# A change to a kernel

A Trainium2 kernel in Tile. Each change is traced through the code before it is run; then its result is given, and at the end why.

## The inputs

From the reference program:

~~~python
D_MODEL = 1024
BATCH = 1
SEQ = 1024
DEPTH = 1
GRID_W = 64
CTX_LEN = 256
D_MIX = D_MODEL
HEAD_DIM = 64
RW_W = D_MIX // 4
RW_H = RW_W // HEAD_DIM
RW_DH = HEAD_DIM
RW_LW = 64
RW_LA = 64
RW_LG = 128
NA_W = D_MIX // 2
NA_H = NA_W // HEAD_DIM
NA_KR = 8
NA_KC = 16
SC_W = D_MIX - RW_W - NA_W
SC_K = 3
PEER_H = 8
PEER_NKEYS = 128
PEER_N = PEER_NKEYS * PEER_NKEYS
PEER_DQ = 256
PEER_TOPK = 16
PEER_CHUNK = 128
NORM_EPS = 1e-6
GN_EPS = 64e-5
NEG_INF = -1e30
IN_SPLITS = (RW_W, RW_W, RW_W, 2 * RW_LW, 2 * RW_LA, RW_LG, NA_W, NA_W, NA_W, SC_W, SC_W, SC_W)
D_IN = sum(IN_SPLITS)
kernel_name = 'hybrid_rwkv7_natten_shortconv_peer_dit'
_drawn_inputs = setup_inputs
def setup_inputs(seed: int = 0) -> dict:
    key = jax.random.key(seed)
    keys = iter(jax.random.split(key, 32))
    nrm = lambda shape, std: std * jax.random.normal(next(keys), shape, jnp.float32)
    L, D = DEPTH, D_MODEL
    return {
        'x': nrm((BATCH, SEQ, D), 1.0),
        'c': nrm((BATCH, D), 1.0),
        'ctx': nrm((BATCH, CTX_LEN, D), 1.0),
        'c_ctx': nrm((D,), 1.0),
        'ada_w': nrm((L, D, 6 * D), 0.5 * D ** -0.5),
        'ada_b': nrm((L, 6 * D), 0.02),
        'norm1_g': 1.0 + nrm((L, D), 0.02),
        'norm2_g': 1.0 + nrm((L, D), 0.02),
        'w_in': nrm((L, D, D_IN), D ** -0.5),
        'rw_w0': jnp.linspace(-5.0, 1.0, RW_W, dtype=jnp.float32) + nrm((L, 2, RW_W), 0.1),
        'rw_w_up': nrm((L, 2, RW_LW, RW_W), 0.5 * RW_LW ** -0.5),
        'rw_a0': nrm((L, 2, RW_W), 0.1),
        'rw_a_up': nrm((L, 2, RW_LA, RW_W), 0.5 * RW_LA ** -0.5),
        'rw_g_up': nrm((L, RW_LG, RW_W), RW_LG ** -0.5),
        'rw_k_k': 0.85 + nrm((L, RW_W), 0.05),
        'rw_k_a': 1.0 + nrm((L, RW_W), 0.05),
        'rw_r_k': nrm((L, RW_H, RW_DH), 0.1),
        'rw_lnx_g': 1.0 + nrm((L, RW_W), 0.02),
        'na_rpb': nrm((L, NA_H, 2 * NA_KR - 1, 2 * NA_KC - 1), 0.1),
        'sc_conv_w': nrm((L, SC_K, SC_W), SC_K ** -0.5),
        'w_out': nrm((L, D_MIX, D), D_MIX ** -0.5),
        'peer_q_w': nrm((L, D, PEER_H * PEER_DQ), D ** -0.5),
        'peer_sub_keys': nrm((L, PEER_H, 2, PEER_NKEYS, PEER_DQ // 2), (PEER_DQ // 2) ** -0.5),
        'peer_u': nrm((L, PEER_N, D), D ** -0.5),
        'peer_v': nrm((L, PEER_N, D), PEER_TOPK ** -0.5),
        'final_g': 1.0 + nrm((D,), 0.02),
    }
def setup_inputs(seed=0):
    import zlib
    import numpy as np
    out = dict(_drawn_inputs(seed))
    spreads = {}
    factors = {'ctx': 2.719,
     'ada_b': 2.822,
     'norm1_g': 6.633,
     'norm2_g': 64.0,
     'rw_w_up': 64.0,
     'rw_a0': 64.0,
     'rw_a_up': 14.946,
     'rw_k_k': 64.0,
     'rw_k_a': 64.0,
     'rw_lnx_g': 64.0,
     'na_rpb': 64.0,
     'final_g': 7.633,
     'c_ctx': 3.387,
     'rw_w0': 8.0,
     'peer_q_w': 3.221,
     'peer_sub_keys': 3.247,
     'peer_u': 3.934,
     'peer_v': 3.206}
    for name, (base, spread) in spreads.items():
        noise = np.random.default_rng([zlib.crc32(name.encode()), seed]).standard_normal(out[name].shape)
        drawn = base * np.exp(spread * noise) if base else spread * noise
        out[name] = jnp.asarray(drawn.astype(out[name].dtype))
    for name, factor in factors.items():
        out[name] = (out[name] * factor).astype(out[name].dtype)
    return out
~~~

## The kernel

This version passes the check below. Parts that the changes do not touch are left out, as marked.

~~~python
# ... lines 1 to 3 stand in the diff
import concourse.tile as tile
from concourse import mybir
from concourse._compat import with_exitstack
F32 = mybir.dt.float32
F32R = mybir.dt.float32r
BF16 = mybir.dt.bfloat16
I32 = mybir.dt.int32
U32 = mybir.dt.uint32
AF = mybir.ActivationFunctionType
OP = mybir.AluOpType
AX = mybir.AxisListType
P = 128
D = 1024
KD = D // P
TC = 256
TL = 1024
T = TC + TL
TBLK = ((0, 256), (256, 512), (768, 512))
LBLK = ((256, 512), (768, 512))
NCH = T // 64
E05 = float(np.exp(np.float32(-0.5)))
(C_ID, C_ONE, C_BD) = range(3)
(C_S0, C_I0, C_S1, C_I1, C_L16, C_L32, C_STK, C_M16, C_X0, C_X1) = range(10)
NCST = 13
# ... lines 28 to 37 stand in the diff
    dbg = dbg or {}
    def tap(name, ap):
        if name in dbg:
            nc.sync.dma_start(dbg[name], ap)
    def pool(name, bufs=1, side="left"):
        return tc.tile_pool(name=name, bufs=bufs, side=side, reuse_waits="tile")
    def ppool(name):
        return tc.tile_pool(name=name, bufs=1, space=bass.MemoryType.PSUM, reuse_waits="tile")
    const = ctx.enter_context(pool("const"))
    dram = ctx.enter_context(tc.tile_pool(name="dram", bufs=1, space=bass.MemoryType.DRAM))
# ... lines 48 to 51 left out
    d_k = dram.tile([P, 2, T], F32, name="d_k")
    d_kk = dram.tile([P, 2, T], F32, name="d_kk")
    d_r = dram.tile([P, 2, TL], F32, name="d_r")
    d_lw = dram.tile([P, T], F32, name="d_lw")
    d_la = dram.tile([P, T], F32, name="d_la")
    d_gt = dram.tile([P, 2, TL], F32, name="d_gt")
    d_v = dram.tile([T, 256], F32, name="d_v")
    d_q = dram.tile([P, 4, TL], F32, name="d_q")
    d_kn = dram.tile([P, 4, T], F32, name="d_kn")
    d_vn = dram.tile([T, 512], F32, name="d_vn")
    d_y = dram.tile([P, KD, TL], F32, name="d_y")
    d_ys = dram.tile([P, 2, 16, 64], F32, name="d_ys")
    d_x1 = dram.tile([TL, D], F32, name="d_x1")
    d_h2 = dram.tile([NG, D], F32, name="d_h2")
    d_u = dram.tile([P, 2, TL], F32, name="d_u")
    d_zb = dram.tile([P, 2, TL], F32, name="d_zb")
    d_h = dram.tile([P, KD, T], F32, name="d_h")
    d_sc = dram.tile([8, P, 16, P], F32, name="d_sc")
    d_ge = dram.tile([P * P, TD], F32, name="d_ge")
    d_g = dram.tile([P * P, TD], F32, name="d_g")
    st_w = ExitStack()
    wst = st_w.enter_context(pool("wst", 2, "right"))
# ... lines 74 to 81 stand in the diff
    n1g = cload("n1g", [P, KD], A["norm1_g"])
    xts = []
    for t0, n in TBLK:
        xts.append(sq.tile([P, KD, n], F32, name=f"xt{t0}", bufs=1))
    nc.sync.dma_start(xts[0], A["xT"][:, :, 0:TC])
    modT = const.tile([P, 48, 2], F32, name="modT")
# ... lines 88 to 95 left out
    def rsqrt(pl, dst, ms, n, eps, scale, tag, get=None):
        get = get or (lambda nm: pl.tile([P, n], F32, tag=nm, name=nm, bufs=1))
# ... lines 98 to 101 left out
        nc.vector.scalar_tensor_tensor(t, ms, eps / scale, t, op0=OP.add, op1=OP.mult)
        nc.vector.scalar_tensor_tensor(t, t, -0.5 * scale, y, op0=OP.mult, op1=OP.mult)
        nc.vector.scalar_tensor_tensor(dst, y, 1.5, t, op0=OP.mult, op1=OP.add)
# ... lines 105 to 111 left out
    nc.vector.tensor_scalar(scc, scc, 0.5, 0.5, op0=OP.mult, op1=OP.add)
    nc.vector.tensor_mul(scc, scc, cc)
    st_p = ExitStack()
    pw1 = st_p.enter_context(ppool("pw1"))
    NBANK = {"ra": 2, "rb": 2, "ch": 1, "pj": 3}
# ... lines 117 to 119 left out
    NWB = 2
    def new_h(blk, i):
        for nm in ("hbh", "hbl"):
            HB[nm] = [wst.tile([P, 512], F32R, tag=f"{nm}{k}", name=f"{nm}{k}_{blk[0]}{i}", bufs=1) for k in range(KD)]
    def split_h(k, x_, n):
        h1 = HB["hbh"][k][:, :n]
        nc.scalar.copy(h1, x_)
        nc.gpsimd.tensor_tensor(HB["hbl"][k][:, :n], x_, h1.bitcast(F32), op=OP.subtract)
    def load_h(t0, n, i):
        new_h((t0, n), i)
        for k2 in range(KD // 2):
            hf = wst.tile([P, 2, 512], F32, tag="w", name=f"hf{k2}_{t0}{i}", bufs=NWB)[:, :, :n]
# ... lines 132 to 134 left out
    def load_w(m):
        w = wst.tile([P, KD, P], F32, tag="w", name=f"w{m}", bufs=NWB)
        nc.sync.dma_start(w, A["w_in"][:, m])
        return w
    def split_w(w, name):
        wh = wst.tile([P, KD, P], F32R, tag="wh", name=f"wh{name}", bufs=2)
        nc.scalar.copy(wh, w)
        wl = wst.tile([P, KD, P], F32R, tag="wl", name=f"wl{name}", bufs=2)
        nc.gpsimd.tensor_tensor(wl, w, wh.bitcast(F32), op=OP.subtract)
        return wh, wl
    def sumsq(b):
        n = TBLK[b][1]
        ps = bank(f"ss{b}", "pj")[:, :n]
        for k in range(KD):
            x2 = sq.tile([P, 512], F32, tag="x2", name=f"x2_{b}{k}", bufs=3)[:, :n]
# ... lines 150 to 156 stand in the diff
        return c_
    def ada_rows(pl, m, scbs, bufs):
        w = pl.tile([P, 2, D], F32, tag="awT", name=f"awT{m}", bufs=bufs)
        i = m if m < 8 else m - 8
        nc.sync.dma_start(w, A["ada_wT"][i:i + 2].rearrange("a p d -> p a d"))
        for a in range(2):
            for j, scb in enumerate(scbs):
# ... lines 164 to 170 stand in the diff
        ps = bank(f"ada{m}", "ra")
        for j in range(2):
            for k in range(KD):
                nc.tensor.matmul(ps[:, 2 * j:2 * j + 2], w[:, j, k, :], scc[:, k, :],
                                 start=k == 0, stop=k == KD - 1)
        nc.vector.tensor_add(modT[:, m:m + 2, :], ps[:, :4].rearrange("p (a b) -> p a b", a=2),
                             ab[:, m:m + 2].unsqueeze(2).to_broadcast([P, 2, 2]))
        ada_rows(sq, m - 8, scbs, 4)
    nc.vector.tensor_add(modT[:, 0:8, :], modT[:, 0:8, :], ab[:, 0:8].unsqueeze(2).to_broadcast([P, 8, 2]))
    sc1 = const.tile([P, KD, 2], F32, name="sc1")
    nc.vector.scalar_tensor_tensor(sc1, modT[:, 8:16, :], 1.0,
                                   n1g.unsqueeze(2).to_broadcast([P, KD, 2]), op0=OP.add, op1=OP.mult)
    def normed(b):
        (t0, n), j, x_ = TBLK[b], int(b == 0), xts[b]
        r_ = sq.tile([P, n], F32, name=f"rst{b}", bufs=1)
        rsqrt(sq, r_, ss[b], n, 1e-6, 1.0 / D, f"rn{n}")
        for k in range(KD):
            nc.vector.tensor_mul(x_[:, k, :], x_[:, k, :], r_)
            nc.scalar.activation(x_[:, k, :], x_[:, k, :], AF.Identity, bias=modT[:, k, j:j + 1], scale=sc1[:, k, j:j + 1])
# ... lines 190 to 195 left out
    for b in (1, 2):
        nc.sync.dma_start(xts[b], A["xT"][:, :, TBLK[b][0]:TBLK[b][0] + 512])
        ss.append(sumsq(b))
    n2g = cload("n2g", [P, KD], A["norm2_g"])
    w0t = cload("w0t", [P, 4], A["rw_w0"])
    a0t = cload("a0t", [P, 4], A["rw_a0"])
    kkt = cload("kkt", [P, 2], A["rw_k_k"])
    kat = cload("kat", [P, 2], A["rw_k_a"])
    rkt = cload("rkt", [P, 2], A["rw_r_k"])
    lnx = cload("lnx", [P, 2, 64], A["rw_lnx_g"])
    cvw = cload("cvw", [P, 2, 3], A["sc_conv_w"])
    gup = cload("gup", [P, 256], A["rw_g_up"])
# ... lines 208 to 210 left out
    st_n.close()
    def proj(m, blk, evac):
        wh, wl = split_w(wpre.pop(0) if wpre else load_w(m), m)
        t0, n = blk
        ps = bank(f"pj{m}_{t0}", "pj")
# ... lines 216 to 218 left out
    def stg(name):
        return wst.tile([P, 512], F32, tag="stg", name=name, bufs=4)
    def spill(dst, off=0, func=None, scale=1.0):
        def f(ps, t0, n):
# ... lines 223 to 227 left out
            nc.scalar.dma_start(dst[:, t0 - off:t0 - off + n], s)
        return f
    def spill_tok(dst, c0):
        def f(ps, t0, n):
            s = stg(f"st{t0}")[:, :n]
            nc.scalar.copy(s, ps)
            pt = bank(f"ptk{c0}{t0}", "pj")
# ... lines 235 to 237 left out
            nc.scalar.copy(s2, pt[:, :n])
            nc.scalar.dma_start(dst[t0:t0 + n, c0:c0 + P].rearrange("(j p) c -> p j c", p=P),
                              s2.rearrange("p (j c) -> p j c", c=P))
        return f
    def kev(h):
        def f(ps, t0, n):
            s = stg(f"ks{h}{t0}")[:, :n]
            nc.scalar.copy(s, ps)
# ... lines 246 to 248 left out
            pn = bank(f"kn{h}{t0}", "pj")
            nc.tensor.matmul(pn[:, :n], onbd, s2, start=True, stop=True)
            rs = stg(f"kr{h}{t0}")[:, :n]
            rsqrt(wst, rs, pn[:, :n], n, 1e-12, 1.0, f"kn{n}", stg)
            nc.vector.scalar_tensor_tensor(rs, s, kkt[:, h:h + 1], rs, op0=OP.mult, op1=OP.mult)
            nc.sync.dma_start(d_kk[:, h, t0:t0 + n], rs)
        return f
    def gev(ps, t0, n):
        s = stg(f"sg{t0}")
        nc.scalar.activation(s, ps, AF.Tanh, scale=0.5)
        nc.vector.tensor_scalar(s, s, 0.5, 0.5, op0=OP.mult, op1=OP.add)
        for h in range(2):
            pg = bank(f"pg{h}{t0}", "pj")
            nc.tensor.matmul(pg, gup[:, h * P:(h + 1) * P], s, start=True, stop=True)
            s2 = stg(f"gt{h}{t0}")
            nc.scalar.copy(s2, pg)
            nc.scalar.dma_start(d_gt[:, h, t0 - TC:t0 - TC + n], s2)
    def rwkv_inputs(blk):
        proj(6, blk, spill(d_lw, func=AF.Tanh))
        proj(7, blk, spill(d_la))
        for h in range(2):
            proj(2 + h, blk, kev(h))
            proj(4 + h, blk, spill_tok(d_v, h * P))
        if blk[0]:
# ... lines 273 to 283 stand in the diff
                zc = stg(f"zc{i}{blk[0]}")
                proj(23 + i, blk, lambda ps, t0, n, zc=zc: nc.scalar.copy(zc, ps))
                def uev(ps, t0, n, i=i, zc=zc):
                    nc.vector.tensor_mul(zc, ps, zc)
                    nc.sync.dma_start(d_u[:, i, t0 - TC:t0 - TC + n], zc)
                proj(25 + i, blk, uev)
                proj(21 + i, blk, spill(d_zb[:, i, :], TC))
    rwkv_inputs(TBLK[0])
    st_c = ExitStack()
    cw = st_c.enter_context(pool("cw"))
    cst = cw.tile([P, NCST - 3, P], F32, name="cst")
    nc.sync.dma_start(cst, A["cst"][:, 3:, :])
# ... lines 296 to 299 left out
    nc.sync.dma_start(wup, A["rw_w_up"])
    nc.sync.dma_start(aup, A["rw_a_up"])
# ... lines 302 to 314 left out
    st_g = ExitStack()
    gp = st_g.enter_context(pool("gp"))
# ... lines 317 to 330 left out
    def b2(ap):
# ... lines 332 to 335 left out
    def batch(step, d):
        g = 0 if step == 0 else (step if d == 0 else 5 - step)
        c0, t0, lat = 4 * g, 256 * g, g > 0
# ... lines 339 to 350 left out
        for h in range(2):
            ci = 2 * d + h
            def gt(name, shape, bufs=1, h=h):
                return gp.tile(shape, F32, tag=name, name=f"{name}_{step}{d}{h}", bufs=bufs)
# ... lines 355 to 365 left out
            if last:
                rb = rot("kx", [P, 4, P], 1)
                bps = bank(f"bo{g}{h}", "ra")
                for a in range(2):
                    q_ = slice(64 * a, 64 * a + 64)
                    nc.vector.scalar_tensor_tensor(rb[q_, :, q_], v4(rc)[q_], rkt[q_, h:h + 1], kr_[q_], op0=OP.mult, op1=OP.mult)
                for u in range(4):
                    nc.tensor.matmul(bps[:, 2 * u:2 * u + 2], rb[:, u, :], ones[:, 0:2], start=True, stop=True)
                nc.vector.tensor_mul(bon[:, h], vS, bps[:, 0:8:2].unsqueeze(2).to_broadcast([P, 4, 64]))
            pw = bank(f"wr{step}{ci}", "ra")
            nc.tensor.matmul(pw[:, :256], wup[:, ci, :], lwt[:, 0, :], start=True, stop=True)
            nc.tensor.matmul(pw[:, 256:], aup[:, ci, :], lwt[:, 1, :], start=True, stop=True)
            th, q, at = gt("th", [P, 256]), gt("q", [P, 256]), gt("at", [P, 256])
            x2, x4 = gt("x2", [P, 256]), gt("x4", [P, 256])
            first = nc.scalar.activation(th, pw[:, :256], AF.Tanh, bias=hb[:, ci:ci + 1], scale=0.5)
            for _ in range(2 if step else 0):
                zs = P * TD // 32
# ... lines 383 to 388 left out
            nc.vector.tensor_scalar(th, th, -0.25 * E05, -0.25 * E05, op0=OP.mult, op1=OP.add)
# ... lines 390 to 394 left out
            nc.vector.scalar_tensor_tensor(x2, x2, 1.0, x4, op0=OP.add, op1=OP.mult)
            nc.vector.scalar_tensor_tensor(x2, th, 1.0, x2, op0=OP.add, op1=OP.mult)
            nc.scalar.activation(th, q, AF.Square, bias=1.0)
            nc.scalar.activation(x4, q, AF.Square, bias=1.0, scale=-1.0)
            de, di = gt("de", [P, 4, 65]), gt("di", [P, 4, 65])
# ... lines 400 to 402 left out
            nc.vector.tensor_scalar(at, at, 0.5, 0.5, op0=OP.mult, op1=OP.add)
            at = v4(at)
            pe, pi = gt("pe", [P, 4, 65]), gt("pi", [P, 4, 65])
            sl = slice(None, None, 1 if d == 0 else -1)
            fl = lambda t_: t_.rearrange("p c t -> p (c t)")[:, sl]
            nc.vector.tensor_tensor_scan(fl(pe), fl(de), d1, 0.0, OP.mult, OP.add)
            nc.vector.tensor_tensor_scan(fl(pi), fl(di), d1, 0.0, OP.mult, OP.add)
            inc, exc, inv = pe[:, :, 1 - d:65 - d], pe[:, :, d:64 + d], pi[:, :, 1 - d:65 - d]
            tot = pe[:, :, 64:65] if d == 0 else pe[:, :, 0:1]
            nb, kd = v4(gt("x2", [P, 256])), v4(gt("x4", [P, 256]))
# ... lines 413 to 419 stand in the diff
            nc.gpsimd.tensor_mul(krd[:, :, 0, :], stk4, tot.to_broadcast([P, 4, 64]))
            bb, kb, kx = (rot(n_, [P, 4, P], 1) for n_ in ("bb", "kb", "kx"))
            for a in range(2):
                ps_, cs_ = slice(64 * a, 64 * a + 64), slice(64 * a, 64 * a + 64)
                nc.gpsimd.tensor_mul(bb[ps_, :, cs_], nb[ps_], inv[ps_])
                nc.gpsimd.tensor_mul(kb[ps_, :, cs_], kd[ps_], inv[ps_])
                nc.scalar.copy(kx[ps_, :, cs_], krd[ps_, :, 2, :])
            totb = tot.to_broadcast([P, 4, P])
            bh, kh = gt("bh", [P, 4, P], 2), gt("bh", [P, 4, P], 2)
            nc.gpsimd.tensor_mul(bh, bb, totb)
            nc.gpsimd.tensor_mul(kh, kb, totb)
            p1, p2 = bank(f"p1_{step}{ci}", "ra"), bank(f"p2_{step}{ci}", "ra")
            o_ = 0 if lat else 64
            for lhs, pp_ in ((bb, p1), (kb, p2)):
                for u in range(4):
                    r_ = krd[:, u, 1:3, :].rearrange("p a b -> p (a b)")[:, o_:]
# ... lines 436 to 441 left out
            E, lk = gt("E", [P, 4, P], 3), gt("lk", [P, 4, P])
            bn, gk = gt("bn", [P, 4, 256], 4), gt("gk", [P, 4, P], 4)
            def msk(dst, src, m):
                nc.vector.tensor_mul(bdv(dst), src.unsqueeze(2).to_broadcast([P, 4, 2, 64]), m)
            ex = v4(gt("q", [P, 256]))
            nc.vector.tensor_mul(ex, p1v[:, :, 1, :], cst[:, C_X0 if d == 0 else C_X1, 0:64].unsqueeze(1).to_broadcast([P, 4, 64]))
            nc.vector.tensor_reduce(E16[:, 4 * h:4 * h + 4, :], ex.rearrange("p u (b c) -> p u c b", c=16), op=OP.add, axis=AX.X)
# ... lines 449 to 453 left out
            kt = gt("kt", [P, 4, P], 4)
            rx = gt("rx", [P, 4, 192], 3)
            for src, dst in ((kx, rx[:, :, 0:P]), (bh, bn[:, :, 0:P]), (kh, kt)):
                ps = bank(f"tr_{step}{ci}", "ra")
                for u in range(4):
                    nc.tensor.transpose(ps[:, u * P:(u + 1) * P], src[:, u, :], ident)
                nc.scalar.copy(dst, ps.rearrange("p (c b) -> p c b", c=4))
            ps = bank(f"lkv_{step}{ci}", "ra")
            for u in range(4):
                nc.tensor.matmul(ps[:, u * 64:(u + 1) * 64], lk[:, u, :], vS[:, u, :], start=True, stop=True)
            nc.scalar.copy(rx[:, :, P:], ps[:, :256].rearrange("p (c b) -> p c b", c=4))
            S[h] = dict(E=E, bn=bn, gk=gk, kt=kt, rx=rx, krd=krd, vS=vS, gt=gt)
# ... lines 466 to 472 left out
        for h in range(2):
            s, ci = S[h], 2 * d + h
            gt = s["gt"]
# ... lines 476 to 556 left out
        if not last:
            nc.scalar.copy(y, src)
# ... lines 559 to 564 left out
        if "ysum" in dbg:
            nc.sync.dma_start(dbg["ysum"][:, :, c0 - 4:c0, :], y)
        st_ = gp.tile([P, 4, 8], F32, tag="st", name=f"st{g}", bufs=1)
        mu, va, rs = st_[:, 0, :], st_[:, 1, :], st_[:, 2, :]
        nc.vector.tensor_reduce(mu.rearrange("p (h c) -> p h c", h=2), y, op=OP.add, axis=AX.X)
# ... lines 570 to 574 left out
        nc.vector.tensor_reduce(va, y2, op=OP.add, axis=AX.X)
# ... lines 576 to 578 left out
        for h in range(2):
# ... lines 580 to 583 left out
            ps = bank(f"yo{h}{g}", "rb")
# ... lines 585 to 587 left out
        nc.sync.dma_start(d_y[:, 0:2, tl:tl + 256], gs)
# ... lines 589 to 593 left out
    load_h(*TBLK[2], 0)
    rwkv_inputs(TBLK[2])
    batch(1, 1)
    for step in range(2, 5):
        for d in range(2):
# ... lines 599 to 610 stand in the diff
            nc.vector.memset(u[:, 0:1], 0.0)
            nc.vector.memset(u[:, TL + 1:TL + 2], 0.0)
            nc.sync.dma_start(u[:, 1:TL + 1], d_u[:, i, :])
            nc.sync.dma_start(zb, d_zb[:, i, :])
            s_ = cvp.tile([P, TL], F32, tag="cs", name=f"cs{i}")
            nc.vector.tensor_scalar_mul(s_, u[:, 0:TL], cvw[:, i, 0:1])
            for j in (1, 2):
# ... lines 618 to 653 stand in the diff
            for i, qb in enumerate(qbs):
# ... lines 655 to 668 stand in the diff
                pw = bank(f"pw{hd}{qb}", tags[0])
                nc.tensor.matmul(pw[:, :n1], q_, kh[:, kw:kw + n1], start=True, stop=False)
                nc.tensor.matmul(pw[:, :n1], q_, kl[:, kw:kw + n1], start=False, stop=True)
                pc = bank(f"pc{hd}{qb}", tags[0])
                for c0, kc in ((0, 0), (256, kw + n1)):
                    nc.tensor.matmul(pc[:, c0:c0 + 256], q_, kh[:, kc:kc + 256], start=True, stop=False)
                    nc.tensor.matmul(pc[:, c0:c0 + 256], q_, kl[:, kc:kc + 256], start=False, stop=True)
                nc.vector.tensor_tensor_reduce(s[:, 256:256 + n1], pw[:, :n1], bi[:, :n1], 1.0, NEG, OP.add, OP.max, m2[:, 0:1])
                nc.vector.tensor_reduce(m2[:, 1:2], pc[:, :256], op=OP.max, axis=AX.X)
                nc.vector.tensor_tensor_reduce(s[:, 256 + n1:nt], pc[:, 256:], bi[:, n1:], 1.0, m2[:, 0:1], OP.add, OP.max, m2[:, 2:3])
                nc.vector.tensor_scalar(m2[:, 3:4], m2[:, 1:2], m2[:, 2:3], -1.0, op0=OP.max, op1=OP.mult)
                nc.scalar.activation(s[:, 0:256], pc[:, :256], AF.Exp, bias=m2[:, 3:4], accum_out=m2[:, 4:5])
                nc.scalar.activation(s[:, 256:nt], s[:, 256:nt], AF.Exp, bias=m2[:, 3:4], accum_out=m2[:, 5:6])
# ... lines 682 to 688 stand in the diff
                    for j in range(jn):
                        nc.tensor.transpose(ps[:, j * P:(j + 1) * P], s[:, (j0 + j) * P:(j0 + j + 1) * P], ident)
                    dst = pT[:, j0:j0 + jn, :].rearrange("p a b -> p (a b)")
                    if j0 == 0:
                        nc.scalar.copy(dst, ps[:, :jn * P])
                    else:
# ... lines 695 to 701 stand in the diff
        for i, qb in enumerate(qbs):
            ps = bank(f"yt{qb}", tags[1])
            for f in range(4):
                nc.tensor.transpose(ps[:, f * P:(f + 1) * P], yns[i][:, f * P:(f + 1) * P], ident)
            yt = na.tile([P, 4, P], F32, tag="yt", name=f"yt{qb}", bufs=1)
# ... lines 707 to 712 stand in the diff
        nt = n // P
        def split_w2(src, name):
            w = tp_.tile([P, KD, P], F32, tag="w", name=f"v{name}", bufs=2)
            nc.sync.dma_start(w, src)
            wh = tp_.tile([P, KD, P], F32R, tag="wh", name=f"vh{name}", bufs=2)
            nc.scalar.copy(wh, w)
            wl = tp_.tile([P, KD, P], F32R, tag="wl", name=f"vl{name}", bufs=2)
            nc.gpsimd.tensor_tensor(wl, w, wh.bitcast(F32), op=OP.subtract)
            return wh, wl
        ah = tp_.tile([P, KD, 384], F32R, tag="ah", name=f"ah{gi}")[:, :, :n]
        al = tp_.tile([P, KD, 384], F32R, tag="al", name=f"al{gi}")[:, :, :n]
        x1 = tp_.tile([P, KD, 384], F32, tag="x1", name=f"x1_{gi}")[:, :, :n]
        for k in range(KD):
            nc.sync.dma_start(x1[:, k, :], A["xT"][:, k, TC + f0:TC + f0 + n])
            yk = tp_.tile([P, 384], F32, tag="yk", name=f"yk{gi}{k}", bufs=2)[:, :n]
            nc.sync.dma_start(yk, d_y[:, k, f0:f0 + n])
            nc.scalar.copy(ah[:, k, :], yk)
            nc.vector.tensor_tensor(al[:, k, :], yk, ah[:, k, :].bitcast(F32), op=OP.subtract)
        for m in range(KD):
            wh, wl = split_w2(A["w_out"][:, m], f"o{gi}{m}")
            ps = bank(f"o{gi}{m}", "rb")[:, :n]
            for k in range(KD):
# ... lines 735 to 741 stand in the diff
                    for j in range(4):
                        nc.tensor.transpose(ps[:, j * P:(j + 1) * P], x1[:, q * 4 + j, tt * P:(tt + 1) * P], ident)
                    xr = tp_.tile([P, 512], F32, tag="xr", name=f"xr{gi}{tt}{q}", bufs=2)
                    nc.scalar.copy(xr, ps)
                    nc.scalar.dma_start(dst[t0 + tt * P:t0 + (tt + 1) * P, q * 512:(q + 1) * 512], xr)
        pq = bank(f"s2{gi}", "ra")[:, :n]
        for k in range(KD):
# ... lines 749 to 760 stand in the diff
            nc.vector.tensor_mul(x1[:, k, :], x1[:, k, :], r2)
# ... lines 762 to 769 stand in the diff
            for k in range(KD):
                mm3(ps, (wh[:, k, :], wl[:, k, :]), (ah[:, k, :], al[:, k, :]), k == 0, k == KD - 1)
            keys = tp_.tile([P, P], F32, tag="keys", name=f"keys{gi}{hp2}", bufs=2)
            nc.sync.dma_start(keys, A["keysT"][hp2])
            qh = tp_.tile([P, 384], F32, tag="qh", name=f"qh{gi}{hp2}", bufs=2)[:, :n]
            nc.scalar.copy(qh, ps)
            ps = bank(f"sc{gi}{hp2}", "ra")
            for tt in range(nt):
                nc.tensor.matmul(ps[:, tt * P:(tt + 1) * P], qh[:, tt * P:(tt + 1) * P], keys, start=True, stop=True)
            so = tp_.tile([P, 384], F32, tag="so", name=f"so{gi}{hp2}", bufs=2)[:, :n]
            nc.scalar.copy(so, ps[:, :n])
            nc.scalar.dma_start(d_sc[f0 // P:f0 // P + nt, :, hp2, :].rearrange("t p n -> p t n"),
                                so.rearrange("p (t n) -> p t n", n=P))
            yield
    def topk(tt):
        sct = tk.tile([P, 16, P], F32, tag="sc", name=f"sc{tt}", bufs=2)
        nc.sync.dma_start(sct, d_sc[tt])
        tv = tk.tile([P, 16, 16], F32, tag="tv", name=f"tv{tt}")
        ti = tk.tile([P, 16, 16], U32, tag="ti", name=f"ti{tt}")
        for hp2 in range(16):
# ... lines 790 to 795 left out
            yield
        tf = tk.tile([P, 8, 2, 16], BF16, tag="tf", name=f"tf{tt}")
        nc.scalar.copy(tf.rearrange("p a b c -> p (a b c)"), ti.rearrange("p a b -> p (a b)"))
        tvv = tv.rearrange("p (h s) n -> p h s n", s=2)
        a_, b_ = tvv[:, :, 0, :], tvv[:, :, 1, :]
        cand = tk.tile([P, 8, 50], F32, tag="cand", name=f"cand{tt}")
        cpos = 0
        for i0, i1 in ((0, 1), (1, 2), (2, 3), (3, 4), (4, 5), (5, 8), (8, 16)):
            ni, nj = i1 - i0, 16 // (i0 + 1) if i0 < 8 else 1
            dst = cand[:, :, cpos:cpos + ni * nj].rearrange("p h (i j) -> p h i j", j=nj)
            nc.vector.tensor_add(dst, a_[:, :, i0:i1].unsqueeze(3).to_broadcast([P, 8, ni, nj]),
                                 b_[:, :, 0:nj].unsqueeze(2).to_broadcast([P, 8, ni, nj]))
            cpos += ni * nj
        ts_ = tk.tile([P, 8, 16], F32, tag="ts", name=f"ts{tt}")
        tpx = tk.tile([P, 8, 16], U32, tag="tpx", name=f"tpx{tt}")
# ... lines 811 to 825 left out
        for s0, w_ in zip(starts[1:], widths[1:]):
            e_ = tk.tile([P, P], BF16, tag="e_", name=f"e{tt}{s0}", bufs=2)
            nc.vector.tensor_scalar(e_, pf, float(s0), None, op0=OP.is_ge)
            nc.vector.scalar_tensor_tensor(pb[:, 1, :], e_, -float(w_), pb[:, 1, :], op0=OP.mult, op1=OP.add)
            nc.vector.tensor_add(pb[:, 0, :], pb[:, 0, :], e_)
        yield
        ij = tk.tile([P, 2, 8, 16], F32, tag="ij", name=f"ij{tt}")
        for s in range(2):
            eq = tk.tile([P, P, 16], BF16, tag="eq", name=f"eq{tt}{s}")
            nc.vector.tensor_tensor(eq, pb[:, s, :].unsqueeze(2).to_broadcast([P, P, 16]),
                                    iota.unsqueeze(1).to_broadcast([P, P, 16]), op=OP.is_equal)
            e4 = eq.rearrange("p (h k) n -> p h k n", h=8)
            nc.vector.tensor_mul(e4, e4, tf[:, :, s, :].unsqueeze(2).to_broadcast([P, 8, 16, 16]))
            nc.vector.tensor_reduce(ij[:, s], e4, op=OP.add, axis=AX.X)
            yield
        i_, j_ = (ij[:, s].rearrange("p a b -> p (a b)") for s in range(2))
        if tt < GT:
            nc.vector.scalar_tensor_tensor(idx[:, tt, :], i_, 128.0, j_, op0=OP.mult, op1=OP.add)
        else:
            nc.vector.scalar_tensor_tensor(i_, i_, 128.0, j_, op0=OP.mult, op1=OP.add)
            nc.vector.tensor_scalar(idx[:, tt, :], i_, float(TD), tcol[:, tt:tt + 1], op0=OP.mult, op1=OP.add)
        g_ = gate[:, tt, :].rearrange("p (a b) -> p a b", a=8)
        nc.vector.tensor_sub(g_, ts_, ts_[:, :, 0:1].to_broadcast([P, 8, 16]))
        nc.scalar.activation(g_, g_, AF.Exp)
        gs = tk.tile([P, 8], F32, tag="gs", name=f"gs{tt}")
        nc.vector.tensor_reduce(gs, g_, op=OP.add, axis=AX.X)
# ... lines 852 to 855 left out
    def scatter(tt):
        prev, mine = zfill, []
        for h in range(8):
            cur = []
            for s in range(16 * h, 16 * h + 16):
                st = nc.gpsimd.indirect_dma_start(out=gflat, out_offset=bass.IndirectOffsetOnAxis(ap=idx[:, tt, s:s + 1], axis=0),
                                                  in_=gate[:, tt, s:s + 1], in_offset=None, compute_op=OP.add)
# ... lines 863 to 869 left out
                yield
            prev = cur
            mine += cur
        scats.extend(mine)
        last_scat.extend(prev)
# ... lines 875 to 891 stand in the diff
    ex = st_i.enter_context(pool("ex"))
    g2b = ex.tile([P, D], F32, name="g2b")
    for q in range(2):
        ps = bank(f"g2{q}", "pj")
        for j in range(4):
            k = q * 4 + j
            dg = ex.tile([P, P], F32, tag="dg", name=f"dgx{k}")
            nc.vector.tensor_scalar_mul(dg, ident, modT[:, 40 + k, 0:1])
            nc.tensor.matmul(ps[:, j * P:(j + 1) * P], ones, dg, start=True, stop=True)
        nc.scalar.copy(g2b[:, q * 512:(q + 1) * 512], ps)
    UVB, AHEAD = 7, 4
    def finish(tt, acc):
        x1r = ex.tile([P, D], F32, tag="uv", name=f"x1r_{tt}", bufs=UVB)
        nc.sync.dma_start(x1r, d_x1[tt * P:(tt + 1) * P, :])
        fg = ex.tile([P, D], F32, tag="uv", name=f"fg{tt}", bufs=UVB)
        nc.sync.dma_start(fg, A["final_g"])
# ... lines 908 to 911 left out
        rsqrt(ex, sm[:, 1:2], sm[:, 0:1], 1, 1e-6, 1.0 / D, "fn")
        nc.vector.scalar_tensor_tensor(acc, acc, sm[:, 1:2], fg, op0=OP.mult, op1=OP.mult)
        nc.sync.dma_start(out[tt * P:(tt + 1) * P, :], acc)
    def rows(tab, tt, use):
        q = []
        for s in range(P):
            r = ex.tile([P, D], F32, tag="uv", name=f"r{tab[5:]}{tt}_{s}", bufs=UVB)
            nc.gpsimd.indirect_dma_start(out=r, out_offset=None, in_=A[tab],
                                         in_offset=bass.IndirectOffsetOnAxis(ap=idx[:, tt, s:s + 1], axis=0))
# ... lines 921 to 923 left out
            yield
        for i in range(AHEAD):
            use(P - AHEAD + i, q.pop(0))
    def gathered():
        for tt in range(GT):
            h2 = ex.tile([P, D], F32, tag="h2", name=f"h2_{tt}")
            nc.sync.dma_start(h2, d_h2[tt * P:(tt + 1) * P, :])
            act = ex.tile([P, P], F32, tag="act", name=f"act{tt}", bufs=2)
            yield from rows("peer_u", tt, lambda s, u: nc.vector.tensor_tensor_reduce(
                u, u, h2, 1.0, 0.0, OP.mult, OP.add, act[:, s:s + 1]))
            w = ex.tile([P, P], F32, tag="gw", name=f"gw{tt}", bufs=2)
            nc.scalar.activation(w, act, AF.Gelu_apprx_tanh)
            nc.vector.tensor_mul(w, w, gate[:, tt, :])
            acc = ex.tile([P, D], F32, tag="acc", name=f"acc{tt}")
            def add(s, v):
                if s == 0:
                    nc.vector.tensor_scalar_mul(acc, v, w[:, 0:1])
                else:
                    nc.vector.scalar_tensor_tensor(acc, v, w[:, s:s + 1], acc, op0=OP.mult, op1=OP.add)
            yield from rows("peer_v", tt, add)
# ... lines 944 to 946 left out
    def advance(n):
        while done[0] < n:
            done[0] += 1
            next(gat, None)
    def split(pl, src, shape, tag, name, bufs):
        w = pl.tile(shape, F32, tag=tag, name=name, bufs=2)
        nc.sync.dma_start(w, src)
        wh = pl.tile(shape, F32R, tag=tag + "h", name=name + "h", bufs=bufs)
        nc.scalar.copy(wh, w)
# ... lines 956 to 987 stand in the diff
        for tt in range(GT, 8):
# ... lines 989 to 1005 stand in the diff
            ps = bank(f"ds{e}_{t0}", "pj")[:, :n]
            for k in range(KD):
                mm3(ps, (uh[:, k, :], ul[:, k, :]), (h2h[:, k, t0:t0 + n], h2l[:, k, t0:t0 + n]), k == 0, k == KD - 1)
            nc.scalar.activation(ge[:, t0:t0 + n], ps, AF.Gelu_apprx_tanh)
        nc.scalar.dma_start(d_ge[e * P:(e + 1) * P, :], ge)
    drain(sca)
    drain(srt)
    st_u.close()
    st_b.close()
    st_k.close()
    dn = st_i.enter_context(pool("dn", 1, "right"))
    dacc = dn.tile([P, TD // P, D], F32, name="dacc")
    NGRP = P // EB
    for g in range(NGRP):
        ws, vs = [], []
        for j in range(EB):
            e = g * EB + j
            wt = dn.tile([P, TD], F32, tag="dw", name=f"dw{e}", bufs=2)
            nc.sync.dma_start(wt, d_ge[e * P:(e + 1) * P, :])
            gt_ = dn.tile([P, TD], F32, tag="dg", name=f"dgt{e}", bufs=1)
            ld = nc.sync.dma_start(gt_, d_g[e * P:(e + 1) * P, :])
            for c in last_scat:
                tc.add_manual_dep(ld.ins, c.ins.name, SYNC, reason="all gates in place")
            nc.vector.tensor_mul(wt, wt, gt_)
            wh = dn.tile([P, TD], F32R, tag="dwh", name=f"dwh{e}", bufs=EB + 1)
            nc.scalar.copy(wh, wt)
            wl = dn.tile([P, TD], F32R, tag="dwl", name=f"dwl{e}", bufs=EB + 1)
# ... lines 1033 to 1039 stand in the diff
                c_ = slice(tt * P, (tt + 1) * P)
                d_ = slice(q * 512, (q + 1) * 512)
                for j in range(EB):
                    mm3(ps, (ws[j][0][:, c_], ws[j][1][:, c_]), (vs[j][0][:, d_], vs[j][1][:, d_]), j == 0, j == EB - 1)
                if g == 0:
                    nc.scalar.copy(dacc[:, tt, d_], ps)
                else:
                    nc.vector.tensor_add(dacc[:, tt, d_], ps, dacc[:, tt, d_])
    advance(10 ** 6)
    for tt in range(TD // P):
        finish(GT + tt, dacc[:, tt, :])
    st_i.close()
    st_p.close()
def layout(inputs):
# ... lines 1054 to 1056 left out
    fm = lambda a: c(a.reshape(-1, P).T)
    o["xT"] = c(np.concatenate([f["ctx"][0], f["x"][0]], 0).T.reshape(KD, P, T).transpose(1, 0, 2))
    o["c_rows"] = c(np.broadcast_to(np.stack([f["c"][0], f["c_ctx"]]), (P, 2, D)))
# ... lines 1060 to 1062 left out
    o["ada_w"] = blk(w[:, D:2 * D])
    o["ada_wT"] = c(np.concatenate([w[:, :D], w[:, 2 * D:]], 1).T.reshape(40, P, D))
# ... lines 1065 to 1068 left out
    o["rw_w0"] = c(f["rw_w0"][0].reshape(4, P).T)
    o["rw_a0"] = c(f["rw_a0"][0].reshape(4, P).T)
# ... lines 1071 to 1080 left out
    o["sc_conv_w"] = c(f["sc_conv_w"][0].T.reshape(2, P, 3).transpose(1, 0, 2))
# ... lines 1082 to 1107 left out
    for c_, t_ in tri.items():
        k[:, 3 + c_] = same & t_
    for c_, b_ in ((C_L16, 16), (C_L32, 32)):
# ... lines 1111 to 1115 left out
    for c_, t_ in ((C_X0, (i % 64) < j), (C_X1, (i % 64) > j)):
# ... lines 1117 to 1132 left out
~~~

## The check

Each version is built for the chip and then run in the instruction-level simulator with its race detector on. The run must end, and the outputs must be finite and agree with the reference within bounds. A version can fail by a data race, a semaphore race, a deadlock, NaN or inf, wrong values, a read of memory that it has not written, or a refusal by the build. The simulator fills memory that was never written with NaN and refuses most reads of bytes that still belong to an earlier tile. Tile gives a tile its slot at its first write; tiles of one tag take their slots in the order in which the code first writes them, while other ready work may be reordered; a deadlock over slots is found when the kernel is built.

## Change 1, to the kernel above

~~~diff
--- before.py
+++ after.py
@@ -1,3 +1,4 @@
+import itertools
 from contextlib import ExitStack
 import numpy as np
 import concourse.bass as bass
@@ -28,10 +29,10 @@
 GT = 3
 NG = GT * P
 TD = TL - NG
-GROUPS = ((0, 384), (384, 256), (640, 384))
+GROUPS = ((0, 256), (256, 384), (640, 384))
 DBLK = ((0, 256), (256, 384))
 EB = 8
-N_NA, N_G1, N_G2, N_U = 110, 40, 50, 130
+PACE = dict(b1=60, g1=50, b2=40, g2=40, u=300)
 @with_exitstack
 def hybrid_kernel(ctx: ExitStack, tc: tile.TileContext, A: dict, out: bass.AP, dbg=None):
     nc = tc.nc
@@ -74,8 +75,10 @@
     st_n = ExitStack()
     sq = st_n.enter_context(pool("sq", 2, "right"))
     cc = cload("cc", [P, KD, 2], A["cc"])
-    crow = sq.tile([P, 2, D], F32, name="crow", bufs=1)
-    nc.sync.dma_start(crow, A["c_rows"])
+    crl = wst.tile([P, D], F32, name="crl", bufs=1)
+    crc = sq.tile([P, D], F32, name="crc", bufs=1)
+    nc.sync.dma_start(crl, A["c_rows"][:, 0, :])
+    nc.sync.dma_start(crc, A["c_rows"][:, 1, :])
     cst2 = cload("cst2", [P, 3, P], A["cst"][:, 0:3, :])
     ident, ones, onbd = cst2[:, 0, :], cst2[:, 1, :], cst2[:, 2, :]
     ab = cload("ab", [P, 48], A["ada_b"])
@@ -150,7 +153,7 @@
             nc.scalar.activation(x2, xts[b][:, k, :], AF.Square)
             nc.tensor.matmul(ps, ones, x2, start=k == 0, stop=k == KD - 1)
         return ps
-    def silu_rows(pl, c_, t):
+    def silu_rows(c_, t):
         nc.scalar.activation(t, c_, AF.Tanh, scale=0.5)
         nc.vector.tensor_scalar(t, t, 0.5, 0.5, op0=OP.mult, op1=OP.add)
         nc.vector.tensor_mul(c_, c_, t)
@@ -164,7 +167,7 @@
                 o_ = pl.tile([P, D], F32, tag="awo", name=f"awo{m}{a}{j}", bufs=2) if j + 1 < len(scbs) else w[:, a, :]
                 nc.vector.tensor_tensor_reduce(o_, w[:, a, :], scb, 1.0, 0.0, OP.mult, OP.add, modT[:, m + a, j:j + 1])
     ss = [sumsq(0)]
-    scbs = [silu_rows(sq, crow[:, j, :], sq.tile([P, D], F32, tag="awo", name=f"ct{j}", bufs=2)) for j in range(2)]
+    scbs = [silu_rows(c_, sq.tile([P, D], F32, tag="awo", name=f"ct{j}", bufs=2)) for j, c_ in enumerate((crl, crc))]
     for m in range(8, 16, 2):
         w = sq.tile([P, 2, KD, P], F32, tag="aw", name=f"aw{m}", bufs=4)
         nc.sync.dma_start(w, A["ada_w"][:, m - 8:m - 6])
@@ -273,11 +276,18 @@
             for h in range(2):
                 proj(h, blk, spill(d_r[:, h, :], TC))
             proj(8, blk, gev)
+    def more_ada(n):
+        for m in itertools.islice(left, n):
+            w = wst.tile([P, D], F32, tag="w", name=f"awT{m}", bufs=NWB)
+            nc.sync.dma_start(w, A["ada_wT"][m - 8])
+            nc.vector.tensor_tensor_reduce(w, w, crl, 1.0, 0.0, OP.mult, OP.add, modT[:, m, 0:1])
     def other_inputs(blk):
         for i in range(4):
+            more_ada(2)
             proj(13 + i, blk, spill(d_kn[:, i, :]))
             proj(17 + i, blk, spill_tok(d_vn, i * P))
             if blk[0]:
+                more_ada(2)
                 proj(9 + i, blk, spill(d_q[:, i, :], TC, scale=0.125))
         if blk[0]:
             for i in range(2):
@@ -413,7 +423,7 @@
             nc.vector.scalar_tensor_tensor(nb, kk, -1.0, at, op0=OP.mult, op1=OP.mult)
             nc.vector.tensor_scalar(kd, at, -1.0, kat[:, h:h + 1], op0=OP.add, op1=OP.mult)
             nc.vector.scalar_tensor_tensor(kd, kd, 1.0, kr_, op0=OP.add, op1=OP.mult)
-            krd = gt("krd", [P, 4, 3, 64], 4)
+            krd = gt("krd", [P, 4, 3, 64], 3)
             nc.vector.tensor_mul(krd[:, :, 2, :], kk, exc)
             if lat:
                 nc.vector.tensor_mul(krd[:, :, 1, :], v4(rc), inc)
@@ -599,12 +609,15 @@
             batch(step, d)
     st_g.close()
     st_c.close()
+    left = iter(range(16, 48))
     other_inputs(TBLK[2])
     load_h(*TBLK[1], 1)
     other_inputs(TBLK[1])
     load_h(*TBLK[0], 1)
     other_inputs(TBLK[0])
+    more_ada(32)
     st_w.close()
+    nc.vector.tensor_add(modT[:, 16:, 0], modT[:, 16:, 0], ab[:, 16:])
     with pool("cvp", 1, "right") as cvp:
         for i in range(2):
             u, zb = cvp.tile([P, TL + 2], F32, tag="cu", name=f"cu{i}"), cvp.tile([P, TL], F32, tag="cz", name=f"cz{i}")
@@ -618,36 +631,27 @@
                 nc.vector.scalar_tensor_tensor(s_, u[:, j:j + TL], cvw[:, i, j:j + 1], s_, op0=OP.mult, op1=OP.add)
             nc.vector.tensor_mul(s_, zb, s_)
             nc.sync.dma_start(d_y[:, 6 + i, :], s_)
-    st_k = ExitStack()
-    tk = st_k.enter_context(pool("tk", 1, "right"))
-    st_i = ExitStack()
-    ip = st_i.enter_context(pool("ip"))
-    idx = ip.tile([P, 8, P], I32, name="idx")
-    gate = ip.tile([P, 8, P], F32, name="gate")
-    sc2 = ip.tile([P, KD], F32, name="sc2")
-    tcol = ip.tile([P, 8], F32, name="tcol")
-    nc.gpsimd.iota(tcol, pattern=[[P, 8]], base=-NG, channel_multiplier=1, allow_small_or_imprecise_dtypes=True)
-    iota = ip.tile([P, 16], BF16, name="iota")
-    nc.gpsimd.iota(iota, pattern=[[1, 16]], base=0, channel_multiplier=0, allow_small_or_imprecise_dtypes=True)
-    def attend(na, qbs, w0, w1, tags):
+    def attend(na, qbs, w0, w1, tags, nbuf):
         q0, nq, nk = qbs[0] * P, len(qbs) * P, TC + w1 - w0
-        vN = na.tile([P, 10, 512], F32, name=f"vN{q0}", bufs=1)
-        nc.sync.dma_start(vN, d_vn.rearrange("(j p) c -> p j c", p=P))
+        vN = na.tile([P, nk // P, 512], F32, name=f"vN{q0}", bufs=1)
+        nc.sync.dma_start(vN[:, :2], d_vn[:TC].rearrange("(j p) c -> p j c", p=P))
+        nc.sync.dma_start(vN[:, 2:], d_vn[TC + w0:TC + w1].rearrange("(j p) c -> p j c", p=P))
         yns = [na.tile([P, 512], F32, tag=f"yn{i}", name=f"yn{qb}", bufs=1) for i, qb in enumerate(qbs)]
+        ns = TC + (640 if any(4 <= 2 * qb <= 10 for qb in qbs) else 512)
         for hd in range(8):
             f, half = divmod(hd, 2)
             hs = slice(64 * half, 64 * half + 64)
-            kd = na.tile([P, T], F32, tag="kd", name=f"kd{hd}{q0}", bufs=1)[:, :nk]
-            kh = na.tile([P, T], F32R, tag="kh", name=f"kh{hd}{q0}")[:, :nk]
-            qd = na.tile([P, 640], F32, tag="qd", name=f"qd{hd}{q0}")[:, :nq]
-            qs = na.tile([P, 640], F32R, tag="qs", name=f"qs{hd}{q0}")[:, :nq]
+            kd = na.tile([P, nk], F32, tag="kd", name=f"kd{hd}{q0}", bufs=1)
+            kh = na.tile([P, nk], F32R, tag="kh", name=f"kh{hd}{q0}")
+            qd = na.tile([P, nq], F32, tag="qd", name=f"qd{hd}{q0}")
+            qs = na.tile([P, nq], F32R, tag="qs", name=f"qs{hd}{q0}")
             for a in range(2):
                 ds = slice(64 * a, 64 * a + 64)
                 nc.sync.dma_start(kd[ds, :TC], d_kn[hs, f, 0:TC])
                 nc.sync.dma_start(kd[ds, TC:], d_kn[hs, f, TC + w0:TC + w1])
                 nc.sync.dma_start(qd[ds], d_q[hs, f, q0:q0 + nq])
             nc.scalar.copy(kh, kd)
-            kl = na.tile([P, T], F32R, tag="kl", name=f"kl{hd}{q0}")[:, :nk]
+            kl = na.tile([P, nk], F32R, tag="kl", name=f"kl{hd}{q0}")
             nc.gpsimd.tensor_tensor(kl, kd, kh.bitcast(F32), op=OP.subtract)
             nc.scalar.copy(qs, qd)
             nc.vector.tensor_tensor(qs[64:], qd[64:], qs[64:].bitcast(F32), op=OP.subtract)
@@ -655,14 +659,14 @@
                 r = 2 * qb
                 inner = 4 <= r <= 10
                 k0, nw = ((r - 4) * 64, 640) if inner else ((0, 512) if r < 4 else (512, 512))
-                bi = na.tile([P, 640], F32, tag="bi", name=f"bi{hd}{qb}", bufs=3)[:, :nw]
+                bi = na.tile([P, ns - TC], F32, tag="bi", name=f"bi{hd}{qb}", bufs=nbuf[2])[:, :nw]
                 if inner:
                     nc.sync.dma_start(bi, A["rpbm"][hd].rearrange("p a b -> p (a b)"))
                 else:
                     m0 = k0 // 64 - r + 7
                     nc.sync.dma_start(bi, A["rpb"][hd].rearrange("p a b -> p (a b)")[:, m0 * 64:m0 * 64 + nw])
                 q_ = qs[:, i * P:(i + 1) * P]
-                s = na.tile([P, 896], F32, tag="s", name=f"s{hd}{qb}", bufs=4)
+                s = na.tile([P, ns], F32, tag="s", name=f"s{hd}{qb}", bufs=nbuf[0])
                 m2 = na.tile([P, 8], F32, tag="m2", name=f"m2{hd}{qb}", bufs=3)
                 n1, kw = nw - 256, TC + k0 - w0
                 nt = 256 + nw
@@ -682,7 +686,7 @@
                 nc.vector.tensor_add(m2[:, 6:7], m2[:, 4:5], m2[:, 5:6])
                 nc.vector.reciprocal(m2[:, 7:8], m2[:, 6:7])
                 nb_ = nt // P
-                pT = na.tile([P, 7, P], F32, tag="pT", name=f"pT{hd}{qb}", bufs=3)
+                pT = na.tile([P, ns // P, P], F32, tag="pT", name=f"pT{hd}{qb}", bufs=nbuf[1])
                 for j0 in range(0, nb_, 4):
                     jn = min(4, nb_ - j0)
                     ps = bank(f"pt{hd}{qb}{j0}", tags[1])
@@ -695,7 +699,7 @@
                         nc.vector.tensor_copy(dst, ps[:, :jn * P])
                 po = bank(f"po{hd}{qb}", tags[2])
                 for j in range(nb_):
-                    vt_ = j if j < 2 else 2 + k0 // P + (j - 2)
+                    vt_ = j if j < 2 else j + (k0 - w0) // P
                     nc.tensor.matmul(po[:, :64], pT[:, j, :], vN[:, vt_, hd * 64:(hd + 1) * 64], start=j == 0, stop=j == nb_ - 1)
                 nc.vector.tensor_scalar_mul(yns[i][:, hd * 64:(hd + 1) * 64], po[:, :64], m2[:, 7:8])
                 yield
@@ -707,6 +711,21 @@
             nc.scalar.copy(yt, ps.rearrange("p (f b) -> p f b", f=4))
             nc.scalar.dma_start(d_y[:, 2:6, qb * P:(qb + 1) * P], yt)
     NEG = -3.0e38
+    with pool("na", 2, "right") as na:
+        for _ in attend(na, range(0, 2), 0, 512, ("pj", "pj", "pj"), (2, 2, 2)):
+            pass
+    st_k = ExitStack()
+    tk = st_k.enter_context(pool("tk", 1, "right"))
+    st_i = ExitStack()
+    ip = st_i.enter_context(pool("ip"))
+    idx = ip.tile([P, 8, P], I32, name="idx")
+    gate = ip.tile([P, 8, P], F32, name="gate")
+    sc2 = ip.tile([P, KD], F32, name="sc2")
+    nc.vector.scalar_tensor_tensor(sc2, modT[:, 32:40, 0], 1.0, n2g, op0=OP.add, op1=OP.mult)
+    tcol = ip.tile([P, 8], F32, name="tcol")
+    nc.gpsimd.iota(tcol, pattern=[[P, 8]], base=-NG, channel_multiplier=1, allow_small_or_imprecise_dtypes=True)
+    iota = ip.tile([P, 16], BF16, name="iota")
+    nc.gpsimd.iota(iota, pattern=[[1, 16]], base=0, channel_multiplier=0, allow_small_or_imprecise_dtypes=True)
     hd_ = {}
     def group(gi, tp_):
         f0, n = GROUPS[gi]
@@ -735,7 +754,7 @@
                 mm3(ps, (wh[:, k, :], wl[:, k, :]), (ah[:, k, :], al[:, k, :]), k == 0, k == KD - 1)
             nc.vector.scalar_tensor_tensor(x1[:, m, :], ps, modT[:, 16 + m, 0:1], x1[:, m, :], op0=OP.mult, op1=OP.add)
             yield
-        def to_rows(dst, t0):
+        def to_rows(dst, t0, nt):
             for tt in range(nt):
                 for q in range(2):
                     ps = bank(f"xt{gi}{tt}{q}", "ra")
@@ -749,12 +768,12 @@
             x2 = tp_.tile([P, 384], F32, tag="yk", name=f"x2n{gi}{k}", bufs=2)[:, :n]
             nc.scalar.activation(x2, x1[:, k, :], AF.Square)
             nc.tensor.matmul(pq, ones, x2, start=k == 0, stop=k == KD - 1)
-        to_rows(d_x1, f0)
+        to_rows(d_x1, f0, nt)
         r2 = tp_.tile([P, 384], F32, tag="r2", name=f"r2{gi}")[:, :n]
         rsqrt(tp_, r2, pq, n, 1e-6, 1.0 / D, f"rn2{n}" if n == 384 else "rn2s")
-        if gi == 0:
-            ah = tp_.tile([P, KD, 384], F32R, tag="ah", name=f"hh{gi}")
-            al = tp_.tile([P, KD, 384], F32R, tag="al", name=f"hl{gi}")
+        if f0 < NG:
+            ah = tp_.tile([P, KD, 384], F32R, tag="ah", name=f"hh{gi}")[:, :, :n]
+            al = tp_.tile([P, KD, 384], F32R, tag="al", name=f"hl{gi}")[:, :, :n]
         else:
             ah, al = (t[:, :, f0 - NG:f0 - NG + n] for t in hd_["h2"])
         for k in range(KD):
@@ -762,8 +781,11 @@
             nc.scalar.activation(x1[:, k, :], x1[:, k, :], AF.Identity, bias=modT[:, 24 + k, 0:1], scale=sc2[:, k:k + 1])
             nc.vector.tensor_copy(ah[:, k, :], x1[:, k, :])
             nc.gpsimd.tensor_tensor(al[:, k, :], x1[:, k, :], ah[:, k, :].bitcast(F32), op=OP.subtract)
-        if gi == 0:
-            to_rows(d_h2, 0)
+            if f0 < NG < f0 + n:
+                nc.scalar.copy(hd_["h2"][0][:, k, :f0 + n - NG], ah[:, k, NG - f0:].bitcast(F32))
+                nc.scalar.copy(hd_["h2"][1][:, k, :f0 + n - NG], al[:, k, NG - f0:].bitcast(F32))
+        if f0 < NG:
+            to_rows(d_h2, f0, (min(NG, f0 + n) - f0) // P)
         for hp2 in range(16):
             wh, wl = split_w2(A["q_w"][:, hp2], f"q{gi}{hp2}")
             ps = bank(f"q{gi}{hp2}", "rb")[:, :n]
@@ -875,17 +897,6 @@
     def drain(gen):
         for _ in gen:
             pass
-    with pool("na", 2, "right") as na, pool("mp") as mp:
-        crl, ctl = (mp.tile([P, D], F32, name=n_) for n_ in ("crl", "ctl"))
-        nc.sync.dma_start(crl, A["c_rows"][:, 0, :])
-        silu_rows(mp, crl, ctl)
-        left = iter(range(16, 48, 2))
-        for _ in attend(na, range(0, 3), 0, 640, ("pj", "ra", "rb")):
-            m = next(left, None)
-            if m:
-                ada_rows(mp, m, [crl], 2)
-    nc.vector.tensor_add(modT[:, 16:, 0], modT[:, 16:, 0], ab[:, 16:])
-    nc.vector.scalar_tensor_tensor(sc2, modT[:, 32:40, 0], 1.0, n2g, op0=OP.add, op1=OP.mult)
     st_a = ExitStack()
     drain(group(0, st_a.enter_context(pool("tp"))))
     st_a.close()
@@ -956,32 +967,8 @@
         wl = pl.tile(shape, F32R, tag=tag + "l", name=name + "l", bufs=bufs)
         nc.vector.tensor_tensor(wl, w, wh.bitcast(F32), op=OP.subtract)
         return wh, wl
-    st_na = ExitStack()
-    na = st_na.enter_context(pool("nb", 2, "right"))
-    drain(topk(0))
-    for i, _ in enumerate(attend(na, range(3, 8), 128, 1024, ("pj", "ra", "rb"))):
-        advance((i + 1) * N_NA // 40)
-    st_na.close()
-    if "yT" in dbg:
-        nc.sync.dma_start(dbg["yT"], d_y)
-    st_b = ExitStack()
-    hb2 = st_b.enter_context(pool("hb2", 1, "right"))
-    hd_["h2"] = [hb2.tile([P, KD, TD], F32R, name=n_) for n_ in ("h2h", "h2l")]
-    h2h, h2l = hd_["h2"]
-    st_a = ExitStack()
-    tp2 = st_a.enter_context(pool("tp2"))
-    for i, _ in enumerate(group(1, tp2)):
-        advance(N_NA + (i + 1) * N_G1 // 24)
-    tks = {3: topk(3)}
-    for i, _ in enumerate(group(2, tp2)):
-        advance(N_NA + N_G1 + (i + 1) * N_G2 // 24)
-        next(tks[3], None)
-        next(tks[3], None)
-    drain(tks[3])
-    st_a.close()
-    n0 = N_NA + N_G1 + N_G2
     def sorts():
-        for tt in (4, 1, 5, 6, 7, 2):
+        for tt in (0, 3, 4, 1, 5, 6, 7, 2):
             yield from topk(tt)
             sorted_.append(tt)
     def chain():
@@ -989,17 +976,48 @@
             while tt not in sorted_:
                 next(srt)
             yield from scatter(tt)
-    sorted_, sdone = [0, 3], [0]
-    srt, sca = sorts(), chain()
+    sorted_, srt, sca = [], sorts(), chain()
+    gbase, sdone = [0], [0]
+    def beside(gen, n, ng, ns=0, nsort=0, upto=None):
+        g0, s0 = gbase[0], sdone[0]
+        for i, _ in enumerate(gen):
+            advance(g0 + (i + 1) * ng // n)
+            for _ in range(nsort):
+                if upto not in sorted_:
+                    next(srt)
+            while sdone[0] < s0 + (i + 1) * ns // n:
+                sdone[0] += 1
+                next(sca, None)
+        while upto is not None and upto not in sorted_:
+            next(srt)
+        gbase[0] = g0 + ng
+    while 0 not in sorted_:
+        next(srt)
+    tagsb = ("pj", "ra", "rb")
+    with pool("nb1", 2, "right") as na:
+        beside(attend(na, range(2, 5), 0, 896, tagsb, (4, 3, 3)), 24, PACE["b1"])
+    st_b = ExitStack()
+    hb2 = st_b.enter_context(pool("hb2", 1, "right"))
+    hd_["h2"] = [hb2.tile([P, KD, TD], F32R, name=n_) for n_ in ("h2h", "h2l")]
+    h2h, h2l = hd_["h2"]
+    with pool("tp1") as tp2:
+        beside(group(1, tp2), 24, PACE["g1"])
+    with pool("nb2", 2, "right") as na:
+        beside(attend(na, range(5, 8), 384, 1024, tagsb, (4, 3, 3)), 24, PACE["b2"], 60, 3, 3)
+    with pool("tp2") as tp2:
+        beside(group(2, tp2), 24, PACE["g2"], 120, 2, 4)
+    if "yT" in dbg:
+        nc.sync.dma_start(dbg["yT"], d_y)
+    n0, s0 = gbase[0], sdone[0]
     st_u = ExitStack()
     du = st_u.enter_context(pool("du"))
     for e in range(P):
-        while sdone[0] < (e + 1) * (TD + 32) // P:
+        while sdone[0] < s0 + (e + 1) * (TD - s0 + 24) // P:
             sdone[0] += 1
             next(sca, None)
         for _ in range(2):
             next(srt, None)
-        advance(n0 + (e + 1) * N_U // P)
+        advance(n0 + (e + 1) * PACE["u"] // P)
         uh, ul = split(du, A["peer_ut"][e], [P, KD, P], "u", f"du{e}", 3)
         ge = du.tile([P, TD], F32, tag="ge", name=f"ge{e}", bufs=3)
         for t0, n in DBLK:
@@ -1033,7 +1051,7 @@
             nc.vector.tensor_tensor(wl, wt, wh.bitcast(F32), op=OP.subtract)
             ws.append((wh, wl))
             vs.append(split(dn, A["peer_v"][e * P:(e + 1) * P, :], [P, D], "v", f"dv{e}", EB + 1))
-            advance(n0 + N_U + (e + 1) * (GT * 2 * P - n0 - N_U) // 120)
+            advance(n0 + PACE["u"] + (e + 1) * (GT * 2 * P - n0 - PACE["u"]) // 120)
         for tt in range(TD // P):
             for q in range(2):
                 ps = bank(f"dp{g}{tt}{q}", ("ra", "rb")[q])
~~~

### Trace

1. The diff, in order.
- `itertools` is imported. `GROUPS` becomes (0,256),(256,384),(640,384), and `PACE` replaces four pace constants.
- `crow` [P,2,D] splits into `crl` (pool `wst`) and `crc` (pool `sq`). `silu_rows` loses an argument.
- `more_ada` draws tag "w" tiles from `wst` and writes `modT[:, m, 0:1]`. The old adaLN loop inside the first `attend` goes.
- `krd` drops from 4 buffers to 3.
- The `modT[:, 16:, 0]` bias add, `sc2`, and the pools `tk` and `ip` move.
- `attend` gets shapes sized to its window, `nbuf`, and a window-relative `vt_`. It now runs over blocks 0-1, 2-4 and 5-7.
- `group` gets a straddle copy into `h2`, and `to_rows` takes `nt`.
- The tail is re-paced through `beside`. `sorts` now runs (0,3,4,1,5,6,7,2), starting before groups 1 and 2.

2. `crl`/`crc`: `c_rows` stacks c then c_ctx, so `crl` is the latent row and `scbs` keeps its order. Both are filled by DMA before `silu_rows`. `crl` lives until `st_w.close()`, which follows the last `more_ada`.

3. `more_ada`: does it cover 16..47? Block 768 calls it 4×(2+2)=16 times' worth of rows, and block 256 takes another 16. Block 0 and `more_ada(32)` find the iterator empty. Row m reads `ada_wT[m - 8]`; that table drops columns D to 2D, so m=16 gives index 8 and m=47 gives 39, inside the 40. `left` is assigned before the first printed `other_inputs` call. The tile is [P,D], 4096 B, equal to [P,KD,P]. It is written by DMA and read by one VectorE op that depends on nothing later. The bias add comes after all 32, and `sc2` after the add.

4. `krd` with 3 buffers: each batch creates two and reads them last in a later loop of its own. Tile five waits only on an earlier batch's readers. `rx` and `E` already live with 3. Space in that phase is +4096 for `crl` and -3072 for `krd`, so +1024 B. Too many `gp` lines are left out to form that total.

5. `attend` blocks 0-1: nk=768, `vN` has 6 slabs, ns=768, nw=512, kw=256. `pc` reads kh[512:768], and `vt_` runs 0..5. All PSUM tiles use "pj" with 3 banks: pw, pc, pt0, then pt1 in pw's bank once the reduce has read it, then po. Each reuse waits on an earlier reader, so no cycle is visible.

6. `attend` blocks 2-4: nk=1152, 9 slabs. qb=4 has k0=256, kw=512 and ends at 1152; `vt_` tops out at 6+2=8. Blocks 5-7: w0=384, nk=896, 7 slabs. qb=5 has k0=384, offset 0, top 6. qb=6 and 7 have k0=512, offset 1, top 5+1=6; kh ends at 384+256+256=896. All indices fit, and 8 heads × 3 blocks gives the 24 trips.

7. Space for `nb2` beside `hb2`, `tk`, `ip`, `ex`: vN 14336, yn 6144, kd 3584, kh and kl 14336, qd and qs 6144, bi 7680, s 14336, m2 96, pT 10752, yt 2048, in all 79456 B. A group pool of width 384 has w/wh/wl 24576, ah/al/x1 36864, yk 3072, xr 4096, r2 1536, keys 1024, qh and so 6144, which is 77312 B plus the rsqrt scratch. The previous version held such a pool beside the same four pools, so `nb2` lies near a size already placed.

8. `group`: for gi=1, f0=256, n=384 and NG-f0=128, so tail columns 128..383 go to h2[0:256]. gi=2 fills h2[256:640]. `hd_["h2"]` is created before group 1. `to_rows(d_h2, 256, 1)` writes rows 256..383, and group 0 writes 0..255. The ScalarE copies are SBUF to SBUF of values already rounded.

9. Which score tiles exist when? `d_sc[f0 // P:f0 // P + nt]`: group 0 writes d_sc[0] and [1], group 1 writes [2], [3], [4], group 2 writes [5], [6], [7]. Question: does any `topk(tt)` begin before its group?

10. After group 0 the code runs `while 0 not in sorted_: next(srt)`. In `sorts`, `yield from topk(tt)` is followed by `sorted_.append(tt)`. The append of 0 happens only when `topk(0)` is exhausted, in the `next` that resumes after its last yield. Nothing yields after the append. The same `next` therefore loops to tt=3 and enters `topk(3)`, whose opening is `sct = tk.tile(...)`, then `nc.sync.dma_start(sct, d_sc[tt])`, and only after that the hp2 loop with its first `yield`. A final yield hidden in left-out lines 852-855 would not help, since the append still follows it.

11. So the DMA of d_sc[3] is emitted before `beside(group(1, tp2), ...)`, whose `so` stores are the printed writers of d_sc[3]. Tile orders accesses as the code emits them, so the read comes first and group 1's write is held behind it. `d_sc` is one DRAM tile already partly written by group 0. The bytes of slab 3 (P×16×P) have never been written. The simulator fills them with NaN, and the load of `sct` reads them. Could an unseen line fill `d_sc`? None of the printed lines does.

12. The other look-aheads. In b2 the sort of tile 3 spills into `topk(4)`, whose d_sc[4] group 1 has written. `upto=4` in g2 spills into `topk(1)`, written by group 0. The chain reaches 60+120=180 yields: 128 on tile 3, then tile 4, never tile 5 before group 2 ends. Gather tile 0 has its idx and d_h2; tile 1 is first needed near e=28, where two `next(srt)` per trip plus the chain have likely finished `topk(1)`. Only the spill into `topk(3)` is early.

13. Weighing: the early read of d_sc[3] is fixed in program order, certain on every schedule, and no wait can mend it. Nothing earlier in the trace fails on printed lines. The forecast is a read of never-written DRAM at the start of `topk(3)`; if the simulator instead names it by its contents, it appears as NaN.

Verdict before the run: it reads memory that it has not written, or goes out of bounds (chance of passing: 6 in 100).

### Result

The version produced NaN or inf.

~~~text
NonfiniteError: d_sc_77 has 262144 nan elements, 100%
~~~

## Trying a fix

Steps 10 and 11 found this fault: `d_sc_77` is the DRAM tile `d_sc`, and 262144 = 128 × 16 × 128 is the whole slab `d_sc[3]`, all NaN. The repair makes `sorts` pause once a tile is marked sorted, which ends every such spill.

~~~diff
--- before.py
+++ after.py
@@ -972,4 +972,5 @@
             yield from topk(tt)
             sorted_.append(tt)
+            yield
     def chain():
         for tt in range(GT, 8):
~~~

The `next` that appends 0 now stops there, and no sort advances until `b2`, after group 1 has stored `d_sc[3]`. Eight more yields are added; the chain still forces each tile it needs, and the two `next(srt)` per trip sort tile 1 before the gathers want it. No tile or space is added. The remaining risk is a race or wrong value in the later phases that the early NaN stop hid. Chance of passing: 83 in 100.

The patched version passed the check.

The run confirms that slab 3 is now stored before it is loaded and that no second fault was hidden; the patched version was not run on a chip. The patch cures the fault. It gives up the early starts that the spills brought, such as those of `topk(4)` and `topk(1)`: after each finished sort, the next one now starts one `next` later. The other place to mend is the loop before `b1`: `drain(topk(0))`, with tile 0 taken out of the list in `sorts` and put into `sorted_`, though no run tested that.

## Why change 1 failed

The rule that decides the case is Python's: a generator runs on to its next yield, whatever flag its driver watches. Where the yields stand is read from the printed code, and Tile then keeps the load ahead of the later store.

Before the change, `drain(topk(0))` ran one generator alone, and `topk(3)` was first advanced inside group 2's loop, after group 1.

The code settles that a chip would be harmed: tile 3 would sort whatever HBM held, and `topk(3)` never reruns (not run).

The trace in hindsight. The cause is the one the trace reached, though its last step put "a read of never-written DRAM" first and gave NaN as the alternative; the message reports NaN. Steps 10 and 11 decided it, and they hold. Step 11's question about unseen lines filling `d_sc` is settled by the run. The sums 79456 and 77312 and the trip near e=28 recount correctly. Step 4 formed no `gp` total because lines are left out, and step 12's "likely" is an estimate; the pass of the patched version supports both. The trace named no second fault, and none showed.

To carry over. When a change lets one generator run several jobs in turn and its driver stops on a flag set between jobs, check whether the `next` that sets the flag also emits the next job's first reads before their producer.
